# A change to a kernel

A Trainium2 kernel in Tile for eight cores. Each change is traced through the code before it is run; then its result is given, and at the end why.

## The inputs

From the reference program:

~~~python
D_MODEL = 2048
BATCH = 1
SEQ = 256
DEPTH = 1
HEAD_DIM = 128
MIX_WIDTH = D_MODEL
N_HEADS_TOTAL = MIX_WIDTH // HEAD_DIM
N_HEADS_SB = N_HEADS_TOTAL // 2
N_HEADS_DIL = N_HEADS_TOTAL - N_HEADS_SB
SB_WIDTH = N_HEADS_SB * HEAD_DIM
DIL_WIDTH = N_HEADS_DIL * HEAD_DIM
IN_WIDTH = 3 * (SB_WIDTH + DIL_WIDTH)
IN_SPLITS = (SB_WIDTH, 2 * SB_WIDTH, 3 * SB_WIDTH, 3 * SB_WIDTH + DIL_WIDTH, 3 * SB_WIDTH + 2 * DIL_WIDTH)
D_FF = -(-8 * D_MODEL // (3 * 256)) * 256
PLI_DIM = 256
BLOCK = 128
DIL_GROUPS = ((128, 1), (512, 4), (2048, 16))
NUM_BUCKETS = 32
MAX_DISTANCE = 2048
RMS_EPS = 1e-6
kernel_name = "hybrid_stickbreak_dilated_sandwich_trunk"
_first_inputs = setup_float32
_narrow_inputs = setup_float32
~~~

The reference program's inputs, by name, type and shape, before any split over the cores:

~~~text
x: bfloat16 [1, 256, 2048]
p: bfloat16 [1, 1, 256, 256]
ln_mix_pre: bfloat16 [1, 2048]
w_in: bfloat16 [1, 2048, 6144]
ln_head: bfloat16 [1, 2048]
w_out: bfloat16 [1, 2048, 2048]
ln_mix_post: bfloat16 [1, 2048]
rel_bias: bfloat16 [32, 8]
ln_ffn_pre: bfloat16 [1, 2048]
w_gate_up: bfloat16 [1, 2048, 11264]
w_down: bfloat16 [1, 5632, 2048]
ln_ffn_post: bfloat16 [1, 2048]
ln_pli: bfloat16 [1, 2048]
w_pli_gate: bfloat16 [1, 2048, 2048]
w_pli_proj: bfloat16 [1, 256, 2048]
~~~

## The kernel

This version passes the check below.

~~~python
import math
import ml_dtypes
import numpy as np
import concourse.bass as bass
from concourse import mybir
BF = mybir.dt.bfloat16
F16 = mybir.dt.float16
F32 = mybir.dt.float32
ACT = mybir.ActivationFunctionType
ALU = mybir.AluOpType
AX = mybir.AxisListType
ENG = mybir.EngineType
CORES = ("core_a", "core_b", "hbm")
GROUPS = [list(range(8))]
P = 128
KT = 16
EPS = 1e-6
NEG = -1.0e30
HS = 2.0 ** -5
ZS = 1.0 / math.sqrt(128.0)
OUTSTANDING = 3
def input_shard_spec():
    return {
        "w_in": (None, None, "hbm"),
        "ln_head": (None, "hbm"),
        "w_out": (None, "hbm", None),
        "rel_bias": (None, ("core_a", "core_b")),
        "w_down": (None, CORES, None),
        "w_pli_gate": (None, None, CORES),
        "w_pli_proj": (None, None, CORES),
    }
def _bucket(d):
    if d < 16:
        return d
    v = 16 + int(np.float32(np.log(np.float32(d) / np.float32(16))) / np.float32(math.log(2048 / 16)) * np.float32(16))
    return min(v, 31)
def _tables():
    onehot = np.zeros((2, 34, 383), np.float32)
    lnc = np.full((2, 383), NEG, np.float32)
    for j in range(383):
        d = j - 127
        if d > 0:
            lnc[0, j] = 0.0
        if d < 0:
            continue
        c = int(d <= 128) + int(d % 4 == 0) + int(d % 16 == 0)
        onehot[1, _bucket(d), j] = 1.0
        if c:
            lnc[1, j] = math.log(c)
    hi = lnc.astype(ml_dtypes.bfloat16).astype(np.float32)
    onehot[:, 32] = hi
    onehot[:, 33] = lnc - hi
    i = np.arange(P)
    ident = np.eye(P, dtype=np.float32)
    tri = -(i[:, None] >= i[None, :]).astype(np.float32)
    f32 = np.zeros((2, P, 257), np.float32)
    f32[0, :, 0:P] = tri
    f32[0, :, P:2 * P] = -1.0
    f32[0, :, 256] = EPS
    bf = np.zeros((2, P, 2 * P), np.float32)
    bf[:, :, 0:P] = ident[::-1]
    bf[1, :, P:] = ident
    h16 = np.zeros((2, P, P), np.float32)
    h16[1] = math.sqrt(EPS)
    return (onehot.astype(ml_dtypes.bfloat16), f32, bf.astype(ml_dtypes.bfloat16), h16.astype(np.float16),
            ident.astype(ml_dtypes.bfloat16))
def kernel(tc, ins, outs):
    nc = tc.nc
    out = outs[0]
    onehot_np, f32_np, bf_np, h16_np, id_np = _tables()
    onehot_d = nc.inline_tensor(onehot_np, name="c_onehot")
    f32_d = nc.inline_tensor(f32_np, name="c_f32")
    bf_d = nc.inline_tensor(bf_np, name="c_bf")
    h16_d = nc.inline_tensor(h16_np, name="c_h16")
    id_d = nc.inline_tensor(id_np, name="c_id")
    order = tc.manual_schedule(engines={ENG.PE, ENG.Activation, ENG.DVE, ENG.Pool, ENG.SP})
    with (
        tc.sbuf_pool(name="w", bufs=1) as wp,
        tc.sbuf_pool(name="c", bufs=1) as cp,
        tc.sbuf_pool(name="a", bufs=1) as ap,
        tc.psum_pool(name="big", bufs=4) as pb,
        tc.psum_pool(name="sm", bufs=2) as psm,
        tc.psum_pool(name="pz", bufs=2) as pz,
        tc.tile_pool(name="dr", bufs=1, space=bass.MemoryType.DRAM) as dp,
    ):
        def pair(shape, dt, nm):
            return [ap.tile(shape, dt, name=f"{nm}{h}") for h in range(2)]
        ys = pair([P, 8, KT, 16], BF, "ys")
        yr = pair([P, 8, KT, 16], BF, "yr")
        hs = pair([P, KT, 16], BF, "hs")
        hr = pair([P, 8, KT, 16], BF, "hr")
        rs = pair([P, 16], F32, "rs")
        rr = pair([P, 8, 16], F32, "rr")
        zs = ys
        zr = pair([P, 8, KT, 16], BF, "zr")
        us = pair([P, KT, 16], BF, "us")
        ur = pair([P, 8, KT, 16], BF, "ur")
        qs = pair([P, 16], F32, "qs")
        qr = pair([P, 8, 16], F32, "qr")
        os_ = pair([P, 256], BF, "os")
        orr = pair([P, 8, 256], BF, "or")
        shared = [t[:] for t in (*yr, *hr, *rr, *zr, *ur, *qr, *orr)]
        with tc.collective(replica_groups=GROUPS, shared_outs=shared, sems=16) as cc, order:
            sems = iter(cc.sems)
            def allgather(dst, src, pat):
                s = next(sems)
                inc = cc.remote_dma_broadcast_einops(dst[:], src[:], remote_sem=s, repeat=pat)
                cc.wait_inc(s, inc, acquire=[dst[:]])
            def alltoall(dst, src):
                s = next(sems)
                inc = cc.remote_dma_broadcast_einops(
                    dst[:].rearrange("p r k t -> p r (k t)"), src[:].rearrange("p r k t -> p r (k t)"),
                    remote_sem=s, rearrange="R p S f -> S p R f")
                cc.wait_inc(s, inc, acquire=[dst[:]])
            pid = nc.sync.partition_id()
            pid_g = nc.gpsimd.partition_id()
            par = pid & 1
            in_range = "the core index is in range(8)"
            grp = nc.s_assert_within(pid >> 1, 0, 3, skip_runtime_bounds_check_because=in_range)
            par_g = pid_g & 1
            grp_g = nc.s_assert_within(pid_g >> 1, 0, 3, skip_runtime_bounds_check_because=in_range)
            epool = tc.sbuf_pool(name="e", bufs=1)
            ep = epool.__enter__()
            tpool = tc.sbuf_pool(name="te", bufs=2)
            tp = tpool.__enter__()
            bulk = []
            def after(d, e, why):
                tc.add_manual_dep(
                    d.ins, e.ins.name,
                    mybir.DependencyInfo(mybir.DependencyClass.Sync, mybir.DependencyReason.DATA), reason=why)
            def load(o, i, gate=None):
                d = nc.sync.dma_start(out=o, in_=i)
                if gate is not None:
                    after(d, gate, "bulk load behind a send")
                if len(bulk) >= OUTSTANDING:
                    after(d, bulk[-OUTSTANDING], "bulk loads leave room for exchanges")
                bulk.append(d)
            x = ins["x"]
            xt = [ep.tile([P, 2048], BF, name=f"xt{b}") for b in range(2)]
            cid = cp.tile([P, P], BF, name="cid")
            grow = cp.tile([P, P], BF, name="grow")
            nc.gpsimd.memset(grow[:], 0.0)
            relb = cp.tile([34, 2], BF, name="relb")
            nc.gpsimd.memset(relb[32:34, :], 1.0)
            onehot = cp.tile([34, 383], BF, name="onehot")
            nc.scalar.dma_start(out=cid[:], in_=id_d[:, :])
            load(xt[0][:], x[0, 0:P, :])
            identb = cid[:]
            gains = ["ln_mix_pre", "ln_mix_post", "ln_ffn_pre", "ln_ffn_post", "ln_pli"]
            nc.scalar.dma_start(out=relb[0:32, :], in_=ins["rel_bias"][:, :])
            nc.scalar.dma_start(out=grow[0:16, :], in_=ins[gains[0]][0].rearrange("(k p) -> k p", p=P))
            nc.sync.dma_start(out=onehot[:], in_=onehot_d[bass.ds(par, 1), :, :].rearrange("a p n -> (a p) n"))
            cbf = cp.tile([P, 2 * P], BF, name="cbf")
            flip = cbf[:, 0:P]
            identd = cbf[:, P:2 * P]
            nc.gpsimd.dma_start(out=cbf[:], in_=bf_d[bass.ds(par_g, 1), :, :].rearrange("a p n -> (a p) n"))
            ones_1 = cp.tile([P, P], BF, name="ones_1")
            nc.vector.memset(ones_1[:], 1.0)
            ones_h = cp.tile([P, P], BF, name="ones_h")
            nc.vector.memset(ones_h[:], 1.0 / 128)
            ones_d = cp.tile([P, P], BF, name="ones_d")
            nc.vector.memset(ones_d[:], 1.0 / 2048)
            epst = cp.tile([P, 1], F32, name="epst")
            nc.vector.memset(epst[:], EPS)
            lnhs = cp.tile([P, 1], F32, name="lnhs")
            nc.vector.memset(lnhs[:], math.log(HS))
            nc.scalar.preload_act_table_set("natural_log_exp_and_others")
            w_in = ins["w_in"][0].rearrange("(k p) n -> p k n", p=P)
            win = []
            for s in range(3):
                t = ep.tile([P, KT, 256], BF, name=f"win{s}")
                for k in range(2):
                    load(t[:, 8 * k:8 * k + 8, :], w_in[:, 8 * k:8 * k + 8, bass.ds(grp * 256 + s * 1024, 256)])
                win.append(t)
                if s == 0:
                    load(xt[1][:], x[0, P:2 * P, :])
            wout = []
            for s in range(2):
                t = wp.tile([P, 2048], BF, name=f"wout{s}")
                load(t[:], ins["w_out"][0, bass.ds(grp * 256 + s * P, P), :])
                wout.append(t)
            wgu = ins["w_gate_up"][0].rearrange("(k p) n -> p k n", p=P)
            gu_w = []
            for j, n in enumerate((256, 448)):
                gu_w.append((wp.tile([P, KT, n], BF, name=f"wg{j}"), wp.tile([P, KT, n], BF, name=f"wu{j}")))
            def load_gu(j, i, ks=range(4), gate=None):
                c0, n, nch = ((0, 256, 2), (256, 448, 4))[j]
                t = gu_w[j][i]
                st = KT // nch
                for k in ks:
                    if k < nch:
                        load(t[:, st * k:st * k + st, :],
                             wgu[:, st * k:st * k + st, bass.ds(pid * 704 + 5632 * i + c0, n)], gate=gate)
                        gate = None
            load_gu(0, 0)
            load_gu(0, 1)
            def small(shape, dt=F32):
                return psm.tile(shape, dt, name="sm")
            def big(shape, dt=F32):
                return pb.tile(shape, dt, name="big")
            def rsqrt(dst, src, scale=1.0, bias=0.0, eps=None):
                nc.scalar.activation(out=dst, in_=src, func=ACT.Ln, scale=scale, bias=epst[:] if eps is None else eps)
                nc.scalar.activation(out=dst, in_=dst, func=ACT.Exp, scale=-0.5, bias=bias)
            def bck(a, n):
                return a.unsqueeze(2).to_broadcast([P, a.shape[1], n])
            ssx = cp.tile([P, 2, 4], F32, name="ssx")
            rx = cp.tile([P, 2], F32, name="rx")
            dg = [cp.tile([P, 2, P], BF, name=f"dg{b}") for b in range(2)]
            hT = ep.tile([P, KT, 256], F16, name="hT")
            gT = cp.tile([P, P], F32, name="gT")
            gT0 = cp.tile([P, 16], F32, name="gT0")
            def gain(i):
                return gT[:, 16 * i:16 * i + 16]
            bvs = cp.tile([2, 2, 383], BF, name="bvs")
            bvd = dp.tile([2, 2, 512], BF, name="bvd")
            tT = cp.tile([P, 2, 2, 256], BF, name="tT")
            def keep_warm(n):
                ps = big([P, P])
                for i in range(n):
                    nc.tensor.matmul(ps[:], lhsT=ones_1[:], rhs=ones_1[:], start=True, stop=True)
            keep_warm(44)
            bv_ps = small([2, 383])
            nc.tensor.matmul(bv_ps[:], lhsT=relb[:], rhs=onehot[:], start=True, stop=True)
            keep_warm(14)
            junk = [ys[b][:].rearrange("p r k t -> p (r k t)") for b in range(2)]
            nc.scalar.activation(out=junk[0][:, 0:1024], in_=xt[0][:, 0:1024], func=ACT.Square, accum_out=ssx[:, 0, 0:1])
            nc.vector.scalar_tensor_tensor(out=junk[0][:, 1024:2048], in0=xt[0][:, 1024:2048], scalar=1.0,
                                           in1=xt[0][:, 1024:2048], op0=ALU.mult, op1=ALU.mult,
                                           accum_out=ssx[:, 0, 1:2])
            nc.vector.tensor_tensor(out=ssx[:, 0, 2:3], in0=ssx[:, 0, 0:1], in1=ssx[:, 0, 1:2], op=ALU.add)
            nc.scalar.copy(out=bvs[:, 0], in_=bv_ps[:])
            nc.vector.tensor_tensor(out=bvs[:, 1], in0=bv_ps[:], in1=bvs[:, 0], op=ALU.subtract)
            nc.gpsimd.dma_start(out=bvd[:, :, 0:383], in_=bvs[:])
            bsrc = bvd[0:2, 0:2, 0:256]
            for i in range(2):
                nc.gpsimd.dma_start(out=tT[:, :, i], in_=bass.AP(tensor=bsrc.tensor, offset=bsrc.offset + 1024 * i,
                                                                 ap=[[1, P], [512, 2], [1, 256]]))
            cf32 = cp.tile([P, 257], F32, name="cf32")
            nc.gpsimd.dma_start(out=cf32[:], in_=f32_d[bass.ds(par_g, 1), :, :].rearrange("a p n -> (a p) n"))
            for i, g in enumerate(gains):
                if i:
                    nc.gpsimd.dma_start(out=grow[16 * i:16 * i + 16, :], in_=ins[g][0].rearrange("(k p) -> k p", p=P))
            lnh = ins["ln_head"][0].rearrange("(c p) -> c p", p=P)
            nc.gpsimd.dma_start(out=grow[80:82, :], in_=lnh[bass.ds(grp_g * 2, 2), :])
            tri = cf32[:, 0:P]
            negones = cf32[:, P:2 * P]
            epsh = cf32[:, 256:257]
            ones_s = cp.tile([P, P], F16, name="ones_s")
            nc.gpsimd.dma_start(out=ones_s[:], in_=h16_d[bass.ds(par_g, 1), :, :].rearrange("a p n -> (a p) n"))
            rsqrt(rx[:, 0:1], ssx[:, 0, 2:3], scale=1.0 / 2048, bias=lnhs[:])
            gps = small([P, 16], BF)
            nc.tensor.transpose(gps[:], grow[0:16, :], cid[0:16, 0:16])
            nc.vector.tensor_copy(out=gT0[:], in_=gps[:])
            def diag(b):
                nc.vector.tensor_scalar(out=dg[b][:, 0], in0=identb, scalar1=rx[:, b:b + 1], scalar2=None, op0=ALU.mult)
                nc.vector.scalar_tensor_tensor(out=dg[b][:, 1], in0=identb, scalar=rx[:, b:b + 1], in1=dg[b][:, 0],
                                               op0=ALU.mult, op1=ALU.subtract)
            def transpose_x(b, j):
                ps = big([P, 4, P])
                for k in range(4):
                    kt = 4 * j + k
                    for i in range(2):
                        nc.tensor.matmul(ps[:, k, :], lhsT=xt[b][:, kt * P:(kt + 1) * P], rhs=dg[b][:, i],
                                         start=(i == 0), stop=(i == 1))
                if j != 1:
                    nc.vector.tensor_tensor(out=hT[:, 4 * j:4 * j + 4, b * P:(b + 1) * P], in0=ps[:],
                                            in1=bck(gT0[:, 4 * j:4 * j + 4], P), op=ALU.mult)
                else:
                    for k in range(4):
                        kt = 4 * j + k
                        nc.scalar.activation(out=hT[:, kt, b * P:(b + 1) * P], in_=ps[:, k, :], func=ACT.Copy,
                                             scale=gT0[:, kt:kt + 1])
            diag(0)
            for j in range(4):
                transpose_x(0, j)
            nc.scalar.activation(out=junk[1], in_=xt[1][:], func=ACT.Square, accum_out=ssx[:, 1, 2:3])
            rsqrt(rx[:, 1:2], ssx[:, 1, 2:3], scale=1.0 / 2048, bias=lnhs[:])
            diag(1)
            xo = ep.tile([32, 2048], BF, name="xo")
            for h in range(2):
                nc.gpsimd.dma_start(out=xo[16 * h:16 * h + 16, :], in_=x[0, bass.ds(pid_g * 16 + h * P, 16), :])
            pt = ep.tile([P, 2, 256], BF, name="pt")
            nc.gpsimd.dma_start(out=pt[:], in_=ins["p"][0, 0].rearrange("(b p) n -> p b n", p=P))
            wpp = wp.tile([P, 2, 256], BF, name="wpp")
            nc.gpsimd.dma_start(out=wpp[:], in_=ins["w_pli_proj"][0].rearrange("(k p) n -> p k n", p=P))
            qkT = [ap.tile([P, 2, 256], F16, name=f"qk{s}") for s in range(2)]
            vt = ap.tile([P, 2, 256], F16, name="vt")
            def proj_qk(s, h, c):
                ps = big([P, P])
                for kt in range(KT):
                    nc.tensor.matmul(ps[:], lhsT=win[s][:, kt, c * P:(c + 1) * P], rhs=hT[:, kt, h * P:(h + 1) * P],
                                     start=(kt == 0), stop=(kt == KT - 1))
                nc.scalar.activation(out=qkT[s][:, c, h * P:(h + 1) * P], in_=ps[:], func=ACT.Copy,
                                     scale=(ZS / HS if s == 0 else 1.0 / HS))
            def proj_v(h):
                ps = big([P, 256])
                for kt in range(KT):
                    nc.tensor.matmul(ps[:], lhsT=hT[:, kt, h * P:(h + 1) * P], rhs=win[2][:, kt, :],
                                     start=(kt == 0), stop=(kt == KT - 1))
                nc.vector.tensor_scalar(out=vt[:, h], in0=ps[:], scalar1=1.0 / HS, scalar2=None, op0=ALU.mult)
            st = {}
            def att_z(h):
                nb = h + 1
                z = pz.tile([P, 2, nb, P], F32, name="z")
                first = True
                for c in range(2):
                    q = qkT[0][:, c, h * P:(h + 1) * P]
                    for kb in range(nb):
                        off = (h - kb) * P
                        nc.tensor.matmul(z[:, c, kb], lhsT=qkT[1][:, c, kb * P:(kb + 1) * P], rhs=q, start=first,
                                         stop=False, skip_group_check=True)
                        first = False
                        for i in range(2):
                            nc.tensor.matmul(z[:, c, kb], lhsT=flip, rhs=tT[:, i, c, off:off + P], start=False,
                                             stop=(i == 1 and kb == nb - 1 and c == 1), skip_group_check=True)
                zq = pz.tile([P, 2, nb, P], F32, name="z")
                first = True
                for c in range(2):
                    nc.tensor.matmul(zq[:, c], lhsT=qkT[0][:, c, h * P:(h + 1) * P], rhs=qkT[1][:, c, 0:nb * P],
                                     start=first, stop=False, skip_group_check=True)
                    first = False
                    for kb in range(nb):
                        off = (h - kb) * P
                        for i in range(2):
                            nc.tensor.matmul(zq[:, c, kb], lhsT=tT[:, i, c, off:off + P], rhs=flip, start=False,
                                             stop=(i == 1 and kb == nb - 1 and c == 1), skip_group_check=True)
                az = tp.tile([P, 2, 2, P], F32, name="az")[:, :, 0:nb]
                nc.scalar.activation(out=az, in_=z[:], func=ACT.Abs)
                nc.scalar.activation(out=az, in_=az, func=ACT.Exp, scale=-1.0)
                nc.scalar.activation(out=az, in_=az, func=ACT.Ln, bias=1.0)
                mx = tp.tile([P, 2], F32, name="mx")
                nc.vector.tensor_reduce(out=mx[:], in_=zq[:].rearrange("p c k t -> p c (k t)"), axis=AX.X, op=ALU.max,
                                        negate=True)
                dm = tp.tile([P, 2, P], BF, name="dm")
                for c in range(2):
                    nc.vector.tensor_scalar(out=dm[:, c], in0=identd, scalar1=mx[:, c:c + 1], scalar2=None,
                                            op0=ALU.mult)
                sp = tp.tile([P, 2, 2, P], F32, name="sp")[:, :, 0:nb]
                nc.vector.scalar_tensor_tensor(out=sp, in0=z[:], scalar=0.0, in1=az, op0=ALU.max, op1=ALU.add)
                st[h] = z, sp, dm
            def att_tri(h, cs=(0, 1)):
                z, sp, dm = st[h]
                nb = h + 1
                for c in cs:
                    for kb in range(nb):
                        nc.tensor.matmul(z[:, c, kb], lhsT=ones_1[:], rhs=dm[:, c], start=False, stop=False,
                                         skip_group_check=True)
                for c in cs:
                    for kb in range(nb):
                        nc.tensor.matmul(z[:, c, kb], lhsT=tri, rhs=sp[:, c, kb], start=False,
                                         stop=(kb == nb - 1 and c == 1), skip_group_check=True)
                    if nb == 2:
                        nc.tensor.matmul(z[:, c, 0], lhsT=negones, rhs=sp[:, c, 1], start=False, stop=(c == 1),
                                         skip_group_check=True)
            def att_exp(h):
                z, sp, dm = st[h]
                nb = h + 1
                a = tp.tile([P, 2, 2, P], F16, name="asb")[:, :, 0:nb]
                nc.scalar.activation(out=a, in_=z[:], func=ACT.Exp)
                st[h] = a
            def att_pv(h):
                a = st[h]
                nb = h + 1
                o_ps = small([P, 2, 2, P])
                for c in range(2):
                    for kb in range(nb):
                        nc.tensor.matmul(o_ps[:, 0, c], lhsT=vt[:, kb, c * P:(c + 1) * P], rhs=a[:, c, kb],
                                         start=(kb == 0), stop=(kb == nb - 1))
                for kb in range(nb):
                    nc.tensor.matmul(o_ps[:, 1], lhsT=ones_s[:], rhs=a[:, :, kb], start=(kb == 0), stop=(kb == nb - 1))
                sq = tp.tile([P, 2, 2, P], BF, name="hsq")
                nc.scalar.activation(out=sq[:], in_=o_ps[:], func=ACT.Square)
                st[h] = o_ps, sq
            oT = [ap.tile([P, 2, P], BF, name=f"oT{h}") for h in range(2)]
            def att_norm(h):
                o_ps, sq = st[h]
                ms = small([P, 2, P])
                for i in range(2):
                    nc.tensor.matmul(ms[:], lhsT=ones_h[:], rhs=sq[:, i], start=(i == 0), stop=(i == 1))
                r = tp.tile([P, 2, P], F32, name="hr_")
                rsqrt(r[:], ms[:], eps=epsh)
                for c in range(2):
                    nc.vector.scalar_tensor_tensor(out=oT[h][:, c], in0=o_ps[:, 0, c], scalar=gT[:, 80 + c:81 + c],
                                                   in1=r[:, c], op0=ALU.mult, op1=ALU.mult)
            def out_proj(h):
                for j in range(4):
                    ps = big([P, 4, P])
                    for k in range(4):
                        kt = 4 * j + k
                        for s in range(2):
                            nc.tensor.matmul(ps[:, k, :], lhsT=wout[s][:, kt * P:(kt + 1) * P], rhs=oT[h][:, s],
                                             start=(s == 0), stop=(s == 1))
                    dst = ys[h][:, :, 4 * j:4 * j + 4, :].rearrange("p r k t -> p k r t")
                    src = ps[:].rearrange("p k (r t) -> p k r t", r=8)
                    if j % 2:
                        nc.scalar.copy(out=dst, in_=src)
                    else:
                        nc.vector.tensor_copy(out=dst, in_=src)
                alltoall(yr[h], ys[h])
                sent["y", h] = cc.last_trigger
            sent = {}
            x2 = [ap.tile([P, KT, 16], F32, name=f"x2_{h}") for h in range(2)]
            xoT = ap.tile([P, 2, KT, 16], F32, name="xoT")
            gg = cp.tile([P, KT], F32, name="gg")
            xg = ap.tile([P, 2, KT, 16], F32, name="xg")
            def gains_t():
                gps = small([P, P], BF)
                nc.tensor.transpose(gps[:], grow[:], identb)
                nc.vector.tensor_copy(out=gT[:], in_=gps[:])
            def residual():
                nc.vector.tensor_tensor(out=gg[:], in0=gain(1), in1=gain(2), op=ALU.mult)
                xo_ps = small([P, KT, 32], BF)
                for kt in range(KT):
                    nc.tensor.transpose(xo_ps[:, kt, :], xo[:, kt * P:(kt + 1) * P], cid[0:32, 0:32])
                nc.vector.tensor_copy(out=xoT[:].rearrange("p h k t -> p k h t"),
                                      in_=xo_ps[:].rearrange("p k (h t) -> p k h t", h=2))
                for h in range(2):
                    nc.gpsimd.tensor_tensor(out=xg[:, h], in0=xoT[:, h], in1=bck(gain(2), 16), op=ALU.mult)
            hp = ap.tile([P, 2, 256], F32, name="hp")
            def pli_proj():
                p_ps = small([P, 2, 2, P], BF)
                for b in range(2):
                    for k in range(2):
                        nc.tensor.transpose(p_ps[:, k, b, :], pt[:, b, k * P:(k + 1) * P], identb)
                pT_ = ap.tile([P, 2, 2, P], BF, name="pT")
                nc.vector.tensor_copy(out=pT_[:], in_=p_ps[:])
                for c in range(2):
                    ps = small([P, 256])
                    for k in range(2):
                        nc.tensor.matmul(ps[:], lhsT=wpp[:, k, c * P:(c + 1) * P],
                                         rhs=pT_[:, k].rearrange("p b t -> p (b t)"), start=(k == 0), stop=(k == 1))
                    nc.vector.tensor_copy(out=hp[:, c], in_=ps[:])
            def bcr(r):
                return r.unsqueeze(1).to_broadcast([P, KT, 16])
            def stat(src):
                sq = cpool_t([P, KT, 16], BF, "csq")
                nc.scalar.activation(out=sq[:], in_=src, func=ACT.Square)
                ms = small([P, 16])
                for kt in range(KT):
                    nc.tensor.matmul(ms[:], lhsT=ones_d[:], rhs=sq[:, kt, :], start=(kt == 0), stop=(kt == KT - 1))
                return ms
            ctp = tc.sbuf_pool(name="ct", bufs=2)
            ctp_ = ctp.__enter__()
            def cpool_t(shape, dt, nm):
                return ctp_.tile(shape, dt, name=nm)
            def fold(rv):
                ps = pz.tile([P, KT, 16], F32, name="z")
                for r_ in range(8):
                    nc.tensor.matmul(ps[:], lhsT=identb, rhs=rv[:, r_], start=(r_ == 0), stop=(r_ == 7))
                return ps
            ch = {}
            def chain1_fold(h):
                ps = fold(yr[h])
                sq = cpool_t([P, KT, 16], BF, "csq")
                nc.scalar.activation(out=sq[:], in_=ps[:], func=ACT.Square)
                yh = cpool_t([P, KT, 16], F32, "yh")
                nc.vector.tensor_tensor(out=yh[:], in0=ps[:], in1=bck(gg[:], 16), op=ALU.mult)
                yg = cpool_t([P, KT, 16], F32, "yg")
                nc.vector.tensor_tensor(out=yg[:], in0=ps[:], in1=bck(gain(1), 16), op=ALU.mult)
                ch[h] = sq, yh, yg
            def chain1_a(h):
                sq, yh, yg = ch[h]
                ms = small([P, 16])
                for kt in range(KT):
                    nc.tensor.matmul(ms[:], lhsT=ones_d[:], rhs=sq[:, kt, :], start=(kt == 0), stop=(kt == KT - 1))
                r = cpool_t([P, 16], F32, "cr")
                rsqrt(r[:], ms[:])
                nc.vector.tensor_tensor(out=yh[:], in0=yh[:], in1=bcr(r[:]), op=ALU.mult)
                nc.vector.tensor_tensor(out=hs[h][:], in0=yh[:], in1=xg[:, h], op=ALU.add)
                allgather(hr[h], hs[h], "R p k t -> S p R k t")
                sent["h", h] = cc.last_trigger
                nc.vector.tensor_tensor(out=yg[:], in0=yg[:], in1=bcr(r[:]), op=ALU.mult)
                nc.vector.tensor_tensor(out=x2[h][:], in0=yg[:], in1=xoT[:, h], op=ALU.add)
            def chain1_b(h):
                ms = stat(x2[h][:])
                rsqrt(rs[h][:], ms[:])
                allgather(rr[h], rs[h], "R p t -> S p R t")
            def chain2(h):
                ps, sq, yg = z_ps[h]
                ms = small([P, 16])
                for kt in range(KT):
                    nc.tensor.matmul(ms[:], lhsT=ones_d[:], rhs=sq[:, kt, :], start=(kt == 0), stop=(kt == KT - 1))
                r = cpool_t([P, 16], F32, "cr")
                rsqrt(r[:], ms[:])
                nc.vector.tensor_tensor(out=yg[:], in0=yg[:], in1=bcr(r[:]), op=ALU.mult)
                nc.vector.tensor_tensor(out=us[h][:], in0=yg[:], in1=x2[h][:], op=ALU.add)
                allgather(ur[h], us[h], "R p k t -> S p R k t")
            def chain2_b(h):
                ms = stat(us[h][:])
                rsqrt(qs[h][:], ms[:])
                allgather(qr[h], qs[h], "R p t -> S p R t")
            for c in range(2):
                proj_qk(0, 0, c)
            for c in range(2):
                proj_qk(1, 0, c)
            att_z(0)
            proj_v(0)
            att_tri(0)
            att_exp(0)
            gains_t()
            transpose_x(1, 0)
            transpose_x(1, 1)
            att_pv(0)
            transpose_x(1, 2)
            transpose_x(1, 3)
            att_norm(0)
            proj_qk(0, 1, 0)
            residual()
            out_proj(0)
            load_gu(1, 0, gate=sent["y", 0])
            proj_qk(0, 1, 1)
            proj_qk(1, 1, 0)
            proj_qk(1, 1, 1)
            chain1_fold(0)
            att_z(1)
            chain1_a(0)
            load_gu(1, 1, gate=sent["h", 0])
            proj_v(1)
            att_tri(1)
            att_exp(1)
            fT = [ap.tile([P, 6, P], BF, name=f"fT{h}") for h in range(2)]
            def ffn_mix():
                nc.scalar.copy(out=wmx[:, :, 0:64], in_=gu_w[1][0][:, :, 384:448])
                nc.vector.tensor_copy(out=wmx[:, :, 64:128], in_=gu_w[1][1][:, :, 384:448])
            def up_tiles(j):
                tg, tu = gu_w[min(j, 1)]
                if j < 2:
                    return [(tg, 0), (tg, P), (tu, 0), (tu, P)]
                return [(tg, 256), (tu, 256), (wmx, 0)]
            up_ps = {}
            def ffn_up(h, j, tiles=None):
                if (h, j) not in up_ps:
                    up_ps[h, j] = big([P, 4, P])
                ps = up_ps[h, j]
                for i, (t, c0) in enumerate(up_tiles(j)):
                    if tiles is not None and i not in tiles:
                        continue
                    for kt in range(KT):
                        nc.tensor.matmul(ps[:, i, :], lhsT=t[:, kt, c0:c0 + P], rhs=hr[h][:, :, kt, :],
                                         start=(kt == 0), stop=(kt == KT - 1))
                return ps
            def ffn_act(h, j, ps):
                r2 = rr[h][:].rearrange("p r t -> p (r t)")
                def act(gv, uv, dst, n, np_, up0):
                    def r2b(p0):
                        return r2[p0:p0 + np_].unsqueeze(1).to_broadcast([np_, n, P])
                    g1 = tp.tile([P, 2, P], F32, name="g1")[0:np_, 0:n]
                    nc.vector.tensor_tensor(out=g1, in0=gv, in1=r2b(0), op=ALU.mult)
                    s1 = tp.tile([P, 2, P], F32, name="s1")[0:np_, 0:n]
                    nc.scalar.activation(out=s1, in_=g1, func=ACT.Exp, scale=-1.0)
                    u1 = tp.tile([P, 2, P], F32, name="u1")[0:np_, 0:n]
                    nc.vector.tensor_tensor(out=u1, in0=uv, in1=r2b(up0), op=ALU.mult)
                    nc.vector.tensor_tensor(out=u1, in0=u1, in1=g1, op=ALU.mult)
                    nc.scalar.activation(out=s1, in_=s1, func=ACT.Ln, bias=1.0)
                    nc.scalar.activation(out=s1, in_=s1, func=ACT.Exp, scale=-1.0)
                    nc.vector.tensor_tensor(out=dst, in0=s1, in1=u1, op=ALU.mult)
                if j < 2:
                    act(ps[:, 0:2], ps[:, 2:4], fT[h][:, 2 * j:2 * j + 2, :], 2, P, 0)
                else:
                    act(ps[:, 0:1], ps[:, 1:2], fT[h][:, 4:5, :], 1, P, 0)
                    act(ps[0:64, 2:3], ps[64:128, 2:3], fT[h][0:64, 5:6, :], 1, 64, 64)
            def ffn_down(h, j):
                ps = big([P, 4, P])
                for k in range(4):
                    kt = 4 * j + k
                    for c in range(6):
                        nc.tensor.matmul(ps[:, k, :], lhsT=wd[:, c, kt * P:(kt + 1) * P], rhs=fT[h][:, c, :],
                                         start=(c == 0), stop=(c == 5))
                for i in range(2):
                    dst = zs[h][:, :, 4 * j + 2 * i:4 * j + 2 * i + 2, :].rearrange("p r k t -> p k r t")
                    src = ps[:, 2 * i:2 * i + 2].rearrange("p k (r t) -> p k r t", r=8)
                    if i:
                        nc.scalar.copy(out=dst, in_=src)
                    else:
                        nc.vector.tensor_copy(out=dst, in_=src)
            def swap_z(h, k0, k1):
                s_ = next(sems)
                dst = zr[h][:, :, k0:k1, :]
                inc = cc.remote_dma_broadcast_einops(
                    dst.rearrange("p r k t -> p r (k t)"), zs[h][:, :, k0:k1, :].rearrange("p r k t -> p r (k t)"),
                    remote_sem=s_, rearrange="R p S f -> S p R f")
                cc.wait_inc(s_, inc, acquire=[dst])
            z_ps = {}
            def z_fold(h, k0, k1):
                if h not in z_ps:
                    z_ps[h] = pz.tile([P, KT, 16], F32, name="z"), tp.tile([P, KT, 16], BF, name="csq"), \
                        tp.tile([P, KT, 16], F32, name="yg")
                ps, sq, yg = z_ps[h]
                for r_ in range(8):
                    nc.tensor.matmul(ps[:, k0:k1], lhsT=identb, rhs=zr[h][:, r_, k0:k1], start=(r_ == 0), stop=(r_ == 7))
                nc.scalar.activation(out=sq[:, k0:k1], in_=ps[:, k0:k1], func=ACT.Square)
                nc.vector.tensor_tensor(out=yg[:, k0:k1], in0=ps[:, k0:k1], in1=bck(gT[:, 48 + k0:48 + k1], 16),
                                        op=ALU.mult)
            def pli_gain(q):
                nc.vector.tensor_tensor(out=wpg[:, 4 * q:4 * q + 4, :], in0=wpg[:, 4 * q:4 * q + 4, :],
                                        in1=bck(gT[:, 64 + 4 * q:68 + 4 * q], 256), op=ALU.mult)
            def pli_mm(h, cs, t=None):
                if t is None:
                    xs = tp.tile([P, 2, 8, 16], BF, name="xs")
                    nc.gpsimd.tensor_copy(out=xs[:].rearrange("p k r t -> p r k t"),
                                          in_=ur[h][:, :, bass.ds(pid_g * 2, 2), :])
                    th = tp.tile([P, 2, P], F32, name="th")
                    o1 = tp.tile([P, 2, P], BF, name="o1")
                    t = xs, th, o1, {}
                for c in cs:
                    g_ps = t[3][c] = big([P, P])
                    for kt in range(KT):
                        nc.tensor.matmul(g_ps[:], lhsT=wpg[:, kt, c * P:(c + 1) * P], rhs=ur[h][:, :, kt, :],
                                         start=(kt == 0), stop=(kt == KT - 1))
                return t
            def pli_sig(h, t, c):
                xs, th, o1, g_ps = t
                thc = th[:, c]
                nc.vector.tensor_tensor(out=thc, in0=g_ps[c][:], in1=qr[h][:].rearrange("p r t -> p (r t)"),
                                        op=ALU.mult)
                nc.scalar.activation(out=thc, in_=thc, func=ACT.Exp, scale=-1.0)
                nc.scalar.activation(out=thc, in_=thc, func=ACT.Ln, bias=1.0)
                nc.scalar.activation(out=thc, in_=thc, func=ACT.Exp, scale=-1.0)
                nc.vector.tensor_tensor(out=o1[:, c], in0=hp[:, c, h * P:(h + 1) * P], in1=thc, op=ALU.mult)
            def pli_fin(h, t, cs, dst):
                xs, th, o1, _ = t
                o_ps = small([P, len(cs), P])
                for i, c in enumerate(cs):
                    nc.tensor.matmul(o_ps[:, i, :], lhsT=xs[:, c].rearrange("p r t -> p (r t)"), rhs=identb,
                                     start=True, stop=False)
                    nc.tensor.matmul(o_ps[:, i, :], lhsT=o1[:, c, :], rhs=identb, start=False, stop=True)
                lo, hi = cs[0] * P, (cs[-1] + 1) * P
                nc.vector.tensor_copy(out=os_[h][:, lo:hi], in_=o_ps[:].rearrange("p c t -> p (c t)"))
                s_ = next(sems)
                inc = cc.remote_dma_broadcast_einops(dst, os_[h][:, lo:hi], remote_sem=s_, repeat="R p c -> S p R c")
                cc.wait_inc(s_, inc, acquire=[dst])
            ffn_up(0, 0, [0])
            att_pv(1)
            chain1_b(0)
            ffn_up(0, 0, [1])
            att_norm(1)
            ffn_up(0, 0, [2])
            pli_proj()
            out_proj(1)
            ctp.__exit__(None, None, None)
            tpool.__exit__(None, None, None)
            epool.__exit__(None, None, None)
            lpool = tc.sbuf_pool(name="l", bufs=1, reuse_waits="tile")
            lp = lpool.__enter__()
            tpool = tc.sbuf_pool(name="tl", bufs=2, reuse_waits="tile")
            tp = tpool.__enter__()
            ctp_ = tp
            wd = lp.tile([P, 6, 2048], BF, name="wd")
            for h in range(2):
                nc.vector.memset(fT[h][64:128, 5, :], 0.0)
            nc.vector.memset(wd[64:128, 5, :], 0.0)
            wdn = ins["w_down"][0]
            for k in range(5):
                load(wd[:, k, :], wdn[k * P:(k + 1) * P, :])
            load(wd[0:64, 5, :], wdn[640:704, :])
            wpg = lp.tile([P, KT, 256], BF, name="wpg")
            wpgd = ins["w_pli_gate"][0].rearrange("(k p) n -> p k n", p=P)
            for k in range(2):
                load(wpg[:, 8 * k:8 * k + 8, :], wpgd[:, 8 * k:8 * k + 8, :])
            wmx = lp.tile([P, KT, P], BF, name="wmx")
            ffn_up(0, 0, [3])
            ffn_act(0, 0, up_ps[0, 0])
            ffn_up(0, 1, [0, 1, 2])
            chain1_fold(1)
            ffn_up(0, 1, [3])
            chain1_a(1)
            ffn_act(0, 1, up_ps[0, 1])
            ffn_mix()
            ffn_up(0, 2, [0, 1])
            chain1_b(1)
            g = ffn_up(0, 2, [2])
            ffn_act(0, 2, g)
            for j in range(2):
                g = ffn_up(1, j)
                ffn_act(1, j, g)
                pli_gain(2 * j)
                pli_gain(2 * j + 1)
            g = ffn_up(1, 2)
            ffn_act(1, 2, g)
            for j in range(4):
                ffn_down(0, j)
            swap_z(0, 0, 16)
            ffn_down(1, 0)
            ffn_down(1, 1)
            swap_z(1, 0, 8)
            ffn_down(1, 2)
            z_fold(0, 0, 16)
            ffn_down(1, 3)
            swap_z(1, 8, 16)
            chain2(0)
            z_fold(1, 0, 8)
            chain2_b(0)
            g0 = pli_mm(0, [0, 1])
            z_fold(1, 8, 16)
            keep_warm(5)
            chain2(1)
            pli_sig(0, g0, 0)
            pli_sig(0, g0, 1)
            keep_warm(14)
            chain2_b(1)
            pli_fin(0, g0, [0, 1], orr[0][:])
            keep_warm(8)
            g1 = pli_mm(1, [0])
            pli_mm(1, [1], g1)
            pli_sig(1, g1, 0)
            pli_sig(1, g1, 1)
            pli_fin(1, g1, [0], orr[1][:, :, 0:P])
            pli_fin(1, g1, [1], orr[1][:, :, P:256])
            for h in range(2):
                nc.sync.dma_start(out=out[0, h * P:(h + 1) * P, :], in_=orr[h][:].rearrange("p r c -> p (r c)"))
            tpool.__exit__(None, None, None)
            lpool.__exit__(None, None, None)
~~~

## The check

Each version is built for the chip and then run in the instruction-level simulator with its race detector on. The run must end, and the outputs must be finite and agree with the reference within bounds. A version can fail by a data race, a semaphore race, a deadlock, NaN or inf, wrong values, a read of memory that it has not written, or a refusal by the build. The simulator fills memory that was never written with NaN and refuses most reads of bytes that still belong to an earlier tile. Tile gives a tile its slot at its first write; tiles of one tag take their slots in the order in which the code first writes them, while other ready work may be reordered; a deadlock over slots is found when the kernel is built.

## Change 1, to the kernel above

~~~diff
--- before.py
+++ after.py
@@ -230,11 +230,6 @@
             nc.vector.tensor_tensor(out=ssx[:, 0, 2:3], in0=ssx[:, 0, 0:1], in1=ssx[:, 0, 1:2], op=ALU.add)
             nc.scalar.copy(out=bvs[:, 0], in_=bv_ps[:])
             nc.vector.tensor_tensor(out=bvs[:, 1], in0=bv_ps[:], in1=bvs[:, 0], op=ALU.subtract)
-            nc.gpsimd.dma_start(out=bvd[:, :, 0:383], in_=bvs[:])
-            bsrc = bvd[0:2, 0:2, 0:256]
-            for i in range(2):
-                nc.gpsimd.dma_start(out=tT[:, :, i], in_=bass.AP(tensor=bsrc.tensor, offset=bsrc.offset + 1024 * i,
-                                                                 ap=[[1, P], [512, 2], [1, 256]]))
             cf32 = cp.tile([P, 257], F32, name="cf32")
             nc.gpsimd.dma_start(out=cf32[:], in_=f32_d[bass.ds(par_g, 1), :, :].rearrange("a p n -> (a p) n"))
             for i, g in enumerate(gains):
@@ -248,6 +243,7 @@
             ones_s = cp.tile([P, P], F16, name="ones_s")
             nc.gpsimd.dma_start(out=ones_s[:], in_=h16_d[bass.ds(par_g, 1), :, :].rearrange("a p n -> (a p) n"))
             rsqrt(rx[:, 0:1], ssx[:, 0, 2:3], scale=1.0 / 2048, bias=lnhs[:])
+            nc.scalar.dma_start(out=bvd[:, :, 0:383], in_=bvs[:])
             gps = small([P, 16], BF)
             nc.tensor.transpose(gps[:], grow[0:16, :], cid[0:16, 0:16])
             nc.vector.tensor_copy(out=gT0[:], in_=gps[:])
@@ -273,6 +269,10 @@
             diag(0)
             for j in range(4):
                 transpose_x(0, j)
+            bsrc = bvd[0:2, 0:2, 0:256]
+            for i in range(2):
+                nc.scalar.dma_start(out=tT[:, :, i], in_=bass.AP(tensor=bsrc.tensor, offset=bsrc.offset + 1024 * i,
+                                                                 ap=[[1, P], [512, 2], [1, 256]]))
             nc.scalar.activation(out=junk[1], in_=xt[1][:], func=ACT.Square, accum_out=ssx[:, 1, 2:3])
             rsqrt(rx[:, 1:2], ssx[:, 1, 2:3], scale=1.0 / 2048, bias=lnhs[:])
             diag(1)
@@ -510,6 +510,7 @@
             load_gu(1, 0, gate=sent["y", 0])
             proj_qk(0, 1, 1)
             proj_qk(1, 1, 0)
+            pli_proj()
             proj_qk(1, 1, 1)
             chain1_fold(0)
             att_z(1)
@@ -629,14 +630,13 @@
                 s_ = next(sems)
                 inc = cc.remote_dma_broadcast_einops(dst, os_[h][:, lo:hi], remote_sem=s_, repeat="R p c -> S p R c")
                 cc.wait_inc(s_, inc, acquire=[dst])
+            att_pv(1)
             ffn_up(0, 0, [0])
-            att_pv(1)
+            att_norm(1)
+            ffn_up(0, 0, [1])
+            out_proj(1)
+            ffn_up(0, 0, [2])
             chain1_b(0)
-            ffn_up(0, 0, [1])
-            att_norm(1)
-            ffn_up(0, 0, [2])
-            pli_proj()
-            out_proj(1)
             ctp.__exit__(None, None, None)
             tpool.__exit__(None, None, None)
             epool.__exit__(None, None, None)
@@ -650,56 +650,56 @@
                 nc.vector.memset(fT[h][64:128, 5, :], 0.0)
             nc.vector.memset(wd[64:128, 5, :], 0.0)
             wdn = ins["w_down"][0]
-            for k in range(5):
-                load(wd[:, k, :], wdn[k * P:(k + 1) * P, :])
-            load(wd[0:64, 5, :], wdn[640:704, :])
             wpg = lp.tile([P, KT, 256], BF, name="wpg")
             wpgd = ins["w_pli_gate"][0].rearrange("(k p) n -> p k n", p=P)
-            for k in range(2):
-                load(wpg[:, 8 * k:8 * k + 8, :], wpgd[:, 8 * k:8 * k + 8, :])
+            def load_late(gate):
+                for k in range(5):
+                    load(wd[:, k, :], wdn[k * P:(k + 1) * P, :], gate if k == 0 else None)
+                load(wd[0:64, 5, :], wdn[640:704, :])
+                for k in range(2):
+                    load(wpg[:, 8 * k:8 * k + 8, :], wpgd[:, 8 * k:8 * k + 8, :])
             wmx = lp.tile([P, KT, P], BF, name="wmx")
             ffn_up(0, 0, [3])
             ffn_act(0, 0, up_ps[0, 0])
-            ffn_up(0, 1, [0, 1, 2])
+            ffn_up(0, 1, [0])
             chain1_fold(1)
-            ffn_up(0, 1, [3])
+            ffn_up(0, 1, [1])
             chain1_a(1)
+            load_late(sent["h", 1])
+            ffn_up(0, 1, [2, 3])
+            ffn_mix()
+            chain1_b(1)
             ffn_act(0, 1, up_ps[0, 1])
-            ffn_mix()
-            ffn_up(0, 2, [0, 1])
-            chain1_b(1)
-            g = ffn_up(0, 2, [2])
+            g = ffn_up(0, 2)
             ffn_act(0, 2, g)
             for j in range(2):
                 g = ffn_up(1, j)
                 ffn_act(1, j, g)
-                pli_gain(2 * j)
-                pli_gain(2 * j + 1)
             g = ffn_up(1, 2)
             ffn_act(1, 2, g)
-            for j in range(4):
-                ffn_down(0, j)
+            for q in range(4):
+                pli_gain(q)
+                ffn_down(0, q)
             swap_z(0, 0, 16)
             ffn_down(1, 0)
             ffn_down(1, 1)
             swap_z(1, 0, 8)
+            z_fold(0, 0, 16)
             ffn_down(1, 2)
-            z_fold(0, 0, 16)
+            chain2(0)
             ffn_down(1, 3)
             swap_z(1, 8, 16)
-            chain2(0)
             z_fold(1, 0, 8)
             chain2_b(0)
-            g0 = pli_mm(0, [0, 1])
+            keep_warm(8)
             z_fold(1, 8, 16)
             keep_warm(5)
             chain2(1)
+            g0 = pli_mm(0, [0, 1])
+            chain2_b(1)
             pli_sig(0, g0, 0)
             pli_sig(0, g0, 1)
-            keep_warm(14)
-            chain2_b(1)
             pli_fin(0, g0, [0, 1], orr[0][:])
-            keep_warm(8)
             g1 = pli_mm(1, [0])
             pli_mm(1, [1], g1)
             pli_sig(1, g1, 0)
~~~

### Trace

1. Hunks in the diff's order.
   a. The `bvd` store and the two `tT` loads leave the Pool queue.
   b. The store returns as `nc.scalar.dma_start` after `rsqrt(rx[:, 0:1]...)`.
   c. The `tT` loads return on `nc.scalar` after `transpose_x(0, j)`.
   d. `pli_proj()` moves between two `proj_qk` calls: tag "sm", `pT`, `hp`, reads of `pt`, `wpp`.
   e. `att_pv(1)`, `att_norm(1)`, `out_proj(1)`, `chain1_b(0)` are reordered among the `ffn_up(0, 0, ...)` parts: tags "sm", "big", "csq" and the semaphore iterator.
   f. The `wd` and `wpg` loads move into `load_late`, called with `sent["h", 1]`.
   g. `ffn_up(0, 1)` is split differently; `ffn_mix` and `chain1_b(1)` move ahead of `ffn_act(0, 1)`.
   h. `pli_gain(q)` moves before `ffn_down(0, q)`.
   i. In the tail, `z_fold`, `chain2`, `pli_mm`, `pli_sig` and `keep_warm` are reordered: tags "z", "csq", "yg", "cr", "big", "sm".

2. Bias path, hunks a to c. Is `bvs` complete at the store? ACT writes `bvs[:, 0]`, and DVE writes `bvs[:, 1]` by the subtract. Both precede the store in the code, so the dependency is tracked. Can ACT stall for ever there? The subtract on DVE follows only the `ssx` sum, whose ACT input is the Square placed earlier. DVE needs nothing from ACT after the store to reach it, so no cycle forms.

3. The `tT` loads read `bvd`. Element offsets for i=1 are 1024 + 512c + p + n, with p + n at most 127+255=382. The store wrote columns 0:383, so the top index is written. The Trainium skill says two DMAs on one queue are not ordered by the queue; completion must be waited for. Here the access goes through `bsrc.tensor`, the tile just written, and Tile sets the wait. Source and destination are both BF16, so HWDGE sees no cast. First reader of `tT` is `att_z(0)`, after both loads in the code. The ACT copies of `transpose_x(0, 1)` precede the loads and need only PE and `gT0`, so ACT reaches them.

4. Does removing these DMAs from Pool leave something unordered? The following Pool DMAs write `cf32`, `grow` and `ones_s`, none of which depends on `bvd`. They merely start earlier.

5. `pli_proj()`, hunk d. Are `pt` and `wpp` written before it? Both Pool DMAs stand after `diag(1)`, far above. `identb` is `cid`, loaded at the top. `pt` lies in `ep`, which is still open. `hp` is created before the definition. `pT` is allocated in `ap`, once. No name is unbound.

6. "sm" has two slots; first writes now run: `bv_ps`, `gps`, `gps` of `gains_t`, `o_ps(0)`, `ms`, `xo_ps`, `p_ps`, `ps`, `ps`, then `ms` of `chain1_a(0)`. `o_ps(0)` is last read by `att_norm(0)`, before `residual`. `p_ps` is freed by the DVE copy into `pT_`; each later `ps` is freed by its copy into `hp`. At no point are more than two live: while `o_ps(0)` lives only `ms` is added. Next come `o_ps(1)`, `ms` of `att_norm(1)`, `ms` of `chain1_b(0)`. Formerly `chain1_b(0)` took its bank while `o_ps(1)` was live; now it comes after `att_norm(1)` has read it. This is looser.

7. Hunk e, "big" with four slots. `up_ps[0, 0]` is first written after `att_pv(1)` and held until `ffn_act(0, 0)`. `out_proj(1)` needs four more in turn. Could the fourth block? Slots come from a free pool, and the first `out_proj` tile is freed by its `ys` copy on DVE, which waits on nothing later. Three slots therefore cycle. The copies write `ys[1]`, whose former user was the `junk` Square, done long before.

8. Does `chain1_b(0)` after `out_proj(1)` starve anything? Its result `rr[0]` is first read in `ffn_act(0, 0)`, after it. `x2[0]` was written in `chain1_a(0)`. Its `csq` and `cpool_t` use happen before `ctp.__exit__`. The iterator now hands the y1 exchange its semaphore before r0. All eight cores run the same program, so the assignment agrees across cores. The count stays y 2, h 2, r 2, z 3, u 2, q 2, o 3 = 16, equal to `sems=16`.

9. `load_late`, hunk f. `sent["h", 1]` is set by `chain1_a(1)`, immediately before the call, so no KeyError. The gate points backward: the h1 trigger needs `chain1_fold(1)`, y1 data and DVE work, none of which reads `wd` or `wpg`. SP stalls on that gate; what stands behind on SP? The remaining loads and the final stores. Should triggers also sit on SP, h1 is in front and r1 is behind loads that need only their destination space. Those bytes belonged to `ep` tiles, whose last readers (`pli_proj`) stand earlier. Where the trigger queue is decided is not in the printed lines.

10. Are `wd` and `wpg` read before their writes? The first `wd` reader is `ffn_down(0, 0)`, the first `wpg` access `pli_gain(0)`; both follow `load_late`. Row 5 of `wd` is the memset on 64:128 plus the load on 0:64, covering everything. `wmx` is filled by `ffn_mix`, before `ffn_up(0, 2)`. Its sources `gu_w[1]` were loaded with gates y0 and h0, both earlier triggers.

11. Hunk g. `ffn_up(0, 1)` gets parts [0], [1], [2, 3], so all four tiles are written before `ffn_act(0, 1)`. Each part writes its own 128 columns; `start` clears bits only, and finished parts keep their data. `ffn_up(0, 2)` without a list covers three tiles. `chain1_fold(1)` takes a "z" bank: the z and zq of `att_z(1)` were freed by `att_exp(1)` and the max reduction.

12. Hunk h: q from 0 to 3 scales `wpg` slices 0:4, 4:8, 8:12, 12:16, each once. First use is `pli_mm(0)`, later. DVE waits for the `wpg` load before the copy of `ffn_down(0, 0)`; that load needs nothing from `ffn_down`.

13. Tail. "csq" in the new `tp`: fold(1) slot 0, `chain1_b(1)` slot 1, `z_fold(0)` 0, `z_fold(1)` 1, `chain2_b(0)` 0, `chain2_b(1)` 0. `chain2_b(0)` needs the `z_fold(0)` tile free, and `chain2(0)` now stands two calls earlier. `chain2_b(1)` follows `chain2(1)`. "yg": fold(1), z0, z1; fold(1) is finished in `chain1_a(1)`. "z" holds z0 and z1 only.

14. `z_fold(0, 0, 16)` reads `zr[0]`, whose `swap_z(0, 0, 16)` is above. `chain2(0)` sends u0 before `swap_z(1, 8, 16)`; no core needs z1's second half to send u0, so even blocking waits make no ring. `z_fold(1, 8, 16)` follows its swap. `pli_mm(0)` follows the u0 gather; `pli_sig(0)` follows q0. `g0` holds two "big" slots until `pli_sig`, leaving two, and `keep_warm` tiles precede it.

15. Weighing. Every suspicion closes, with only the unseen queue of the exchange triggers leaving residue. The riskiest new access is the `tT` load from `bvd` on ACT, closed by the tracked write `nc.scalar.dma_start(out=bvd[:, :, 0:383], in_=bvs[:])` ahead of it; next is the gated `load_late`, closed by `chain1_a(1)` just above. The forecast is a pass.

Verdict before the run: it passes the check (chance of passing: 85 in 100).

### Result

The version passed the check.

## Why change 1 passed

A near version deadlocked:

~~~text
concourse.bass_interp.DeadlockException: Deadlock detected!
Core 0, ins I-933, BassTilePoolBoundary (release boundary of pool e) from kernel.py::641 deadlocked waiting for instruction I-1341, InstMatmult from kernel.py::424 to complete in instruction I-933
Core 0, ins I-933, BassTilePoolBoundary (release boundary of pool e) from kernel.py::641 deadlocked waiting for instruction I-1342, InstMatmult from kernel.py::424 to complete in instruction I-933
Core 0, ins I-933, BassTilePoolBoundary (release boundary of pool e) from kernel.py::641 deadlocked waiting for instruction I-1990, BassTileRelease from test.py::544 to start in instruction I-933
[cut]
~~~

From that version to this one:

~~~diff
--- before.py
+++ after.py
@@ -511,4 +511,5 @@
             proj_qk(0, 1, 1)
             proj_qk(1, 1, 0)
+            pli_proj()
             proj_qk(1, 1, 1)
             chain1_fold(0)
@@ -675,5 +676,4 @@
                 g = ffn_up(1, j)
                 ffn_act(1, j, g)
-            pli_proj()
             g = ffn_up(1, 2)
             ffn_act(1, 2, g)
~~~

The pass turns on where `pli_proj()` stands. It reads `pt`, and `pt = ep.tile([P, 2, 256], BF, name="pt")` belongs to pool `e`, which `epool.__exit__(None, None, None)` closes. The change removes the call from its old place before that exit and puts it between `proj_qk(1, 1, 0)` and `proj_qk(1, 1, 1)`. It is still ahead of the exit, so the transposes that the boundary waits for stand ahead of it in the written order.

The near version had the call after `ffn_act(1, j, g)`, behind the exit. Its message says the release boundary of pool e waited for two `InstMatmult`, I-1341 and I-1342, which are numbered after the boundary I-933. Counted from the hunk headers of change 1, `kernel.py::641` is the line `epool.__exit__(None, None, None)` of the near version, and `kernel.py::424` is `nc.tensor.transpose(p_ps[:, k, b, :], pt[:, b, k * P:(k + 1) * P], identb)` in `pli_proj`.

A cycle then follows from the code. `tc.manual_schedule` keeps PE in written order, so those transposes stand behind the `ffn_up` calls. These need "big" slots that `ffn_act` frees, and `ffn_act` writes `tp` tiles of the pools opened after the boundary. That chain is likely, as the message does not print it.

The original kernel was protected by calling `pli_proj()` before `out_proj(1)`, also ahead of the exit. No chip run is shown.

The trace in hindsight. The forecast was right. Step 5 decided it with "`pt` lies in `ep`, which is still open", and step 9 repeated it by listing `pli_proj` among the last readers that "stand earlier". Neither step spelled out the cycle that a later call would cause.

Step 2 is false in "follows only the `ssx` sum": on DVE the subtract also follows five memsets and the `scalar_tensor_tensor`, and it needs `bv_ps` from PE and the ACT copy of `bvs[:, 0]`. Its no-cycle result stands, because all of these are issued before the store.

Step 9 is false in naming `pli_proj` as a last reader of `ep`: `proj_v(1)` reads `hT` and `win[2]` after it, still ahead of the exit. It is also false that the loads "need only their destination space": `load` makes each wait for the third bulk load before it as well. Neither changes the result, since everything waited for stands earlier in the code. Step 9 left the trigger queue as an unseen line; the pass shows no deadlock there in the simulator. Step 14's worry about blocking waits falls away: `cc.wait_inc` holds no engine by default. The semaphore count of 16 in step 8 recounts correctly.

To carry over. When a call is moved in a kernel with manually ordered engines, list the pool of each tile it reads and check that the call still stands before that pool's exit, above all when later pools reuse the space.
